# A change to a kernel

A Trainium2 kernel in Tile. Each change is traced through the code before it is run; then its result is given, and at the end why.

## The inputs

From the reference program:

~~~python
D_MODEL = 1024
BATCH = 1
SEQ = 512
DEPTH = 2
CHUNK = 64
N_META = 16
ROPE_THETA = 10000.0
EPS = 1e-6
A_HEADS = 4
A_DK = 128
A_DV = 128
A_CONV = 4
B_HEADS = 4
B_DH = 128
IDX_HEADS = 8
IDX_DIM = 64
TOPK_MAX = 256
TOPK_DIV = 4
Q_BLOCK = 64
D_FF = 2816
FFN_CONV = 3
A_WIDTH = A_HEADS * A_DV
B_WIDTH = B_HEADS * B_DH
IN_SPLITS = (A_HEADS * A_DK, A_HEADS * A_DK, A_WIDTH, A_WIDTH, A_HEADS, A_HEADS,
             B_WIDTH, B_DH, B_DH, IDX_HEADS * IDX_DIM, IDX_DIM, IDX_HEADS)
IN_COLS = sum(IN_SPLITS)
SPLIT_POINTS = tuple(int(c) for c in np.cumsum(IN_SPLITS)[:-1])
kernel_name = "hybrid_gdn_dsa_convffn_meta"
_drawn_inputs = setup_inputs
def setup_inputs(seed: int = 0) -> dict:
    key = jax.random.key(seed)
    ks = jax.random.split(key, 24)
    L, D = DEPTH, D_MODEL
    f32 = jnp.float32
    def nrm(k, shape, scale):
        return jax.random.normal(k, shape, f32) * scale
    def gain(k, shape):
        return 1.0 + nrm(k, shape, 0.02)
    a_init = jax.random.uniform(ks[5], (L, A_HEADS), f32, 1.0, 16.0)
    dt = jnp.exp(jax.random.uniform(ks[6], (L, A_HEADS), f32, math.log(1e-3), math.log(1e-1)))
    return {
        "x": nrm(ks[0], (BATCH, SEQ, D), 1.0),
        "meta_tokens": nrm(ks[1], (N_META, D), 0.5),
        "norm_mix": gain(ks[2], (L, D)),
        "w_in": nrm(ks[3], (L, D, IN_COLS), D ** -0.5),
        "conv_a": nrm(ks[4], (L, A_CONV, 2 * A_HEADS * A_DK + A_WIDTH), 0.5),
        "a_log": jnp.log(a_init),
        "dt_bias": dt + jnp.log(-jnp.expm1(-dt)),
        "a_out_norm": gain(ks[7], (L, A_DV)),
        "q_norm": gain(ks[8], (L, B_DH)),
        "k_norm": gain(ks[9], (L, B_DH)),
        "kidx_norm": gain(ks[10], (L, IDX_DIM)),
        "w_branch_a": nrm(ks[11], (L, A_WIDTH, D), A_WIDTH ** -0.5),
        "w_branch_b": nrm(ks[12], (L, B_WIDTH, D), B_WIDTH ** -0.5),
        "w_gate": nrm(ks[13], (L, D, 2 * D), D ** -0.5),
        "b_gate": nrm(ks[14], (L, 2 * D), 0.1),
        "w_out": nrm(ks[15], (L, D, D), D ** -0.5),
        "norm_ffn": gain(ks[16], (L, D)),
        "w_up": nrm(ks[17], (L, D, 2 * D_FF), D ** -0.5),
        "conv_ffn": nrm(ks[18], (L, FFN_CONV, D_FF), 0.5),
        "w_down": nrm(ks[19], (L, D_FF, D), D_FF ** -0.5),
    }
def setup_inputs(seed=0):
    import zlib
    import numpy as np
    out = dict(_drawn_inputs(seed))
    spreads = {}
    factors = {'a_out_norm': 5.133,
     'q_norm': 8.0,
     'k_norm': 8.0,
     'kidx_norm': 4.836,
     'b_gate': 2.824,
     'norm_ffn': 2.952}
    for name, (base, spread) in spreads.items():
        noise = np.random.default_rng([zlib.crc32(name.encode()), seed]).standard_normal(out[name].shape)
        drawn = base * np.exp(spread * noise) if base else spread * noise
        out[name] = __import__('jax').numpy.asarray(drawn.astype(out[name].dtype))
    for name, factor in factors.items():
        out[name] = (out[name] * factor).astype(out[name].dtype)
    return out
~~~

## The kernel

This version passes the check below. Parts that the changes do not touch are left out, as marked.

~~~python
from contextlib import ExitStack
import numpy as np
import concourse.bacc as bacc
import concourse.bass as bass
import concourse.tile as tile
from concourse import mybir
from concourse.bass_utils import run_bass_kernel_spmd
F32 = mybir.dt.float32
F32R = mybir.dt.float32r
I32 = mybir.dt.int32
AF = mybir.ActivationFunctionType
ALU = mybir.AluOpType
PSUM = bass.MemoryType.PSUM
DRAM = bass.MemoryType.DRAM
L, D, T, NM, SEQ = 2, 1024, 528, 16, 512
KT = D // 128
FF = 2816
FT = FF // 128
EPS = 1e-6
BIG = 1e30
WC = 4
HI = 100000
SEL = -3e38
SP = 5
INV = -2e38
UP = (1, 3, 6, 8, 10, 13)
V_CONVA, V_CONVF, V_BG, V_AON = 0, 48, 114, 130
V_QN, V_KN, V_KI, V_ALOG, V_DT, V_END = 131, 132, 260, 324, 328, 332
C_ID = 0
C_TRI = 128
C_MK = C_TRI + 192
C_LM = C_MK + 128
C_I64 = C_LM + 384
C_M0 = C_I64 + 64
C_END = C_M0 + 144
E_CA, E_SA, E_CI, E_SI = 0, 320, 640, 800
E_TRI = 960
E_TOT = E_TRI + 384
E_SEL = E_TOT + 384
E_END = E_SEL + 384
F_C, F_S, F_END = 0, T, 2 * T
def _rope(dim):
    e = (np.arange(0, dim, 2, dtype=np.float32) / np.float32(dim)).astype(np.float64)
    inv = np.float32(1) / np.power(10000.0, e).astype(np.float32)
    ang = (np.arange(T, dtype=np.float32)[:, None] * inv[None, :]).astype(np.float64)
    return np.cos(ang).astype(np.float32), np.sin(ang).astype(np.float32)
def _tok(t):
    out = np.zeros((128, 5) + t.shape[1:], np.float32)
    out[:, 0] = t[:128]
    for i in range(4):
        out[:, i + 1] = t[NM + 128 * i:NM + 128 * i + 128]
    return out
def _consts():
    c = np.zeros((128, C_END), np.float32)
    e = np.zeros((128, E_END), np.float32)
    p = np.arange(128)
    c[:, C_ID:C_ID + 128] = np.eye(128)
    s, m = p[:, None], p[None, :] % 64
    tri = [(s < 16) & (s <= m), (s < 64) & (s <= m), (s >= 64) & (s - 64 <= m)]
    tot = [(s < 16) & (m >= 0), (s < 64) & (m >= 0), (s >= 64) & (m >= 0)]
    sel = [(s == m) & (m < 16), s == m, s - 64 == m]
    for i in range(3):
        c[:, C_TRI + 64 * i:C_TRI + 64 * i + 64] = tri[i][:, :64]
        e[:, E_TRI + 128 * i:E_TRI + 128 * i + 128] = tri[i]
        e[:, E_TOT + 128 * i:E_TOT + 128 * i + 128] = tot[i]
        e[:, E_SEL + 128 * i:E_SEL + 128 * i + 128] = sel[i]
    r, f = (p % 64)[:, None], np.arange(64)[None, :]
    c[:, C_MK:C_MK + 64] = f < r
    c[:, C_MK + 64:C_MK + 128] = f >= r
    for lv in range(6):
        b = 1 << lv
        c[:, C_LM + 64 * lv:C_LM + 64 * lv + 64] = ((r // (2 * b) == f // (2 * b)) & ((r // b) % 2 == 1)
                                                   & ((f // b) % 2 == 0))
    c[:, C_I64:C_I64 + 64] = r == f
    ca, sa = _rope(128)
    ci, si = _rope(64)
    e[:, E_CA:E_CA + 320] = _tok(ca).reshape(128, -1)
    e[:, E_SA:E_SA + 320] = _tok(sa).reshape(128, -1)
    e[:, E_CI:E_CI + 160] = _tok(ci).reshape(128, -1)
    e[:, E_SI:E_SI + 160] = _tok(si).reshape(128, -1)
    c[:64, C_M0 + NM + 64:C_M0 + 144] = -BIG
    co, so = _rope(128)
    f = np.concatenate([np.concatenate([co.T, co.T], 0), np.concatenate([so.T, -so.T], 0)], 1)
    return c, e, f
AR = 6720
def trunk(tc, a):
    nc = tc.nc
    es = ExitStack()
    with es:
        _trunk(es, tc, nc, a)
def _trunk(es, tc, nc, a):
    pool = lambda n, b, **k: es.enter_context(tc.tile_pool(name=n, bufs=b, **k))
    p1 = pool("p1", 1)
    pw = pool("pw", 2)
    p2 = pool("p2", 2)
    pp = {t: pool("ps_" + t, 2, space=PSUM) for t in "agsx"}
    dr = pool("dr", 1, space=DRAM)
    V, S, G, PE = nc.vector, nc.scalar, nc.gpsimd, nc.tensor
    mul, add, sub, mx, mn = ALU.mult, ALU.add, ALU.subtract, ALU.max, ALU.min
    def sm(shape, name="sm", tag="x"):
        t = pp[tag].tile([128, 512], F32, tag=tag, name=name)
        n = int(np.prod(shape[1:]))
        v = t[:shape[0], :n]
        if len(shape) == 2:
            return v
        names = "abcd"[:len(shape) - 1]
        return v.rearrange("p (%s) -> p %s" % (" ".join(names), " ".join(names)),
                           **{k: s for k, s in zip(names, shape[1:])})
    def acc(tag, n):
        return [pp[tag].tile([128, 512], F32, tag=tag, name="a") for _ in range(n)]
    cst = p1.tile([128, C_END], F32, name="cst")
    gains = p1.tile([128, 16 * L], F32, name="gains")
    hsrc = [a["h0"][:, k, :] for k in range(KT)]
    ident = cst[:, C_ID:C_ID + 128]
    onesr = p1.tile([128, 128], F32R, name="onesr")
    one = p1.tile([128, 1], F32, name="one")
    V.memset(one, 1.0)
    S.activation(onesr, one.to_broadcast([128, 128]), AF.Copy)
    wt = p2.tile([128, T], F32, tag="cv", name="wt", bufs=2)[:, :512]
    V.memset(wt, 0.0)
    wp = sm([128, 512], "wp", "a")
    for i in range(4):
        PE.matmul(wp, wt[:, :128], wt, start=(i == 0), stop=(i == 3))
    def cc(o, n):
        return cst[:, o:o + n]
    vecs = []
    def load_vec(l):
        v = p1.tile([128, V_END], F32, tag="vec", name=f"vec{l}")
        nc.scalar.dma_start(v, a["vec"][l])
        vecs.append(v)
    def rsqrt(y, x, n, E=None):
        E = E or V
        t = p2.tile([128, 16], F32, tag="rt", name="rt", bufs=2)[:y.shape[0], :n]
        if len(y.shape) == 3:
            t = t.rearrange("p (a b) -> p a b", a=y.shape[1])
        E.tensor_scalar(y.bitcast(I32), x.bitcast(I32), -0.5, float(0x5f3759df), op0=mul, op1=add)
        for _ in range(3):
            E.tensor_tensor(t, y, y, op=mul)
            E.scalar_tensor_tensor(t, t, -0.5, x, op0=mul, op1=mul)
            E.scalar_tensor_tensor(y, t, 1.5, y, op0=add, op1=mul)
    class Norm:
        def __init__(self, l, which):
            self.off = 16 * l + 8 * which
            self.x = []
            self.sq = p1.tile([128, T], F32, tag="sqacc", name="sqacc")
        def feed(self, k, hk, t0=0):
            g = gains[:, self.off + k:self.off + k + 1]
            x = p1.tile([128, 2, T], F32R, tag=f"X{k}", name=f"X{k}")
            S.activation(x[:, 0, t0:], hk[:, t0:], AF.Copy, scale=g)
            V.scalar_tensor_tensor(x[:, 1, t0:], hk[:, t0:], g, x[:, 0, t0:].bitcast(F32), op0=mul, op1=sub)
            self.x.append(x)
            if k == 0:
                S.activation(self.sq[:, t0:], hk[:, t0:], AF.Square)
            else:
                t = p2.tile([128, T], F32, tag="th", name="sqt", bufs=2)
                S.activation(t[:, t0:], hk[:, t0:], AF.Square)
                V.tensor_tensor(self.sq[:, t0:], self.sq[:, t0:], t[:, t0:], op=add)
        def stats(self, t0, tag):
            ps = sm([128, 5], "nps", tag)
            st = p1.tile([128, 5], F32, tag="st", name="st", bufs=2)
# ... lines 161 to 165 left out
            ms = p1.tile([128, 5], F32, tag="ms", name="ms", bufs=2)
# ... lines 167 to 170 left out
        def rows(self, after, tag):
            rb = p1.tile([128, T], F32, tag="rb", name="rb")
            b0, b1 = sm([128, 400], "rbp", tag), sm([128, 128], "rbp", tag)
            for i in range(5):
                with tc.issue_after(after[i // 4]):
                    n = NM if i == 0 else 128
                    o = b1 if i == 4 else b0[:, 0 if i == 0 else NM + 128 * (i - 1):][:, :n]
                    PE.matmul(o, self.st[:, i:i + 1].to_broadcast([128, 128]), ident[:, :n], start=True, stop=True)
            with tc.high_priority(HI):
                S.activation(rb[:, :400], b0, AF.Copy)
                S.activation(rb[:, 400:], b1, AF.Copy)
            self.rb = rb
    def weights(src, n):
        return two(stage(src, n), n)
    def stage(src, n):
        w = pw.tile([128, WC * 128], F32, tag="wst", name="wst", bufs=4)[:, :n]
        nc.sync.dma_start(w, src)
        return w
    def two(w, n):
        h = pw.tile([128, WC * 128], F32R, tag="wh", name="wh", bufs=3)[:, :n]
        lo = pw.tile([128, WC * 128], F32R, tag="wl", name="wl", bufs=3)[:, :n]
        with tc.high_priority(HI):
            if len(w.shape) == 3:
                h, lo = [t.rearrange("p (a b) -> p a b", a=w.shape[1]) for t in (h, lo)]
            S.activation(h, w, AF.Copy)
            V.tensor_tensor(lo, w, h.bitcast(F32), op=sub)
        return h, lo
    def spans(t0, halves=False):
        if t0 == NM and not halves:
            return [slice(t0, T)]
        m = (t0 + T) // 4 * 2
        return [slice(t0, m), slice(m, T)]
    def denses(srcs, kts, rhs, t0, tags, halves=False):
# ... lines 204 to 221 left out
    def dense(src, kts, rhs, t0, tag="a", halves=False):
        return denses([src], kts, rhs, t0, [tag], halves)[0]
    def seven(src, ks, ops, sums, X1, X2, C0, C1, C2, first, steps):
        def mm3(o, st, w, c, x):
            for ww, part in ((w[0], 0), (w[0], 1), (w[1], 0)):
                PE.matmul(o, ww[:, c:c + 128], x[:, part], start=st, stop=False, skip_group_check=True)
                st = False
        base, np_ = [0], []
        for k, n in ks:
            np_.append(n)
            base.append(base[-1] + n)
        def run(jobs, w, i, stride, off):
            for o, res, name, blk in jobs:
                for q in range(np_[i]):
                    mm3(o, first(res) if i == 0 and q == 0 else False, w, off * blk + stride * q, ops[base[i] + q][name])
        raw, ss, wa = [], [], []
        def load(i, u):
            k, n = ks[i]
            return stage(src[u][:, k * 128:k * 128 + 256 * n], 256 * n).rearrange("p (q c) -> p q c", q=n)
        def combine(i):
            r = raw[i]
            t12, t34 = [t[:, :256 * np_[i]].rearrange("p (a q c) -> p a q c", a=2, q=np_[i]) for t in sums(i)]
            A = [r[b // 2][:, :, 128 * (b % 2):128 * (b % 2) + 128] for b in range(4)]
            with tc.high_priority(HI):
                V.tensor_tensor(t12[:, 0], A[2], A[3], op=add)
                V.tensor_tensor(t34[:, 0], A[0], A[2], op=sub)
                V.tensor_tensor(t12[:, 1], t12[:, 0], A[0], op=sub)
                V.tensor_tensor(t34[:, 1], A[1], t12[:, 1], op=sub)
            ss.append([t.rearrange("p a q c -> p (a q c)") for t in (t12, t34)])
        top = [load(i, 0) for i in range(2)]
        raw = [[top[i], load(i, 1)] for i in range(2)]
        n = range(len(ks))
        for i in range(2):
            wa.append(two(raw[i][0].rearrange("p q c -> p (q c)"), 256 * np_[i]))
        for i in n:
            if i == 2:
                raw.append([load(2, 0), load(2, 1)])
                wa.append(two(raw[2][0].rearrange("p q c -> p (q c)"), 256 * np_[2]))
            combine(i)
        for i in n:
            run([(X1, "X1", "B11", 0), (C0, 0, "B21", 1)], wa[i], i, 256, 128)
        steps[0]()
        for i in n:
            w = [t.rearrange("p q c -> p (q c)") for t in two(raw[i][1][:, :, 128:], 128 * np_[i])]
            run([(C2, 2, "T4", 0)], w, i, 128, 0)
        for i in n:
            run([(X2, "X2", "T2", 1), (X1, "X1", "T1", 0)], two(ss[i][0], 256 * np_[i]), i, 128, 128 * np_[i])
        steps[1]()
        for i in n:
            run([(C1, 1, "B22", 1), (X2, None, "T3", 0)], two(ss[i][1], 256 * np_[i]), i, 128, 128 * np_[i])
        steps[2]()
    def bc(ap, shape):
        return ap.to_broadcast(shape)
    def layer(l, nm, before=None):
        nonlocal hsrc
        last = l == L - 1
        t0, tq = (NM - 2, 10) if last else (0, 0)
        X = nm.x
        def vc(o, n=1):
            return vecs[l][:, o:o + n]
        Q = lambda i, shape, dt=F32, name=None: p1.tile(shape, dt, tag=f"Q{i}", name=name or f"Q{i}")
        def tokproj(src, cols, tts, banks, before=None, skip=0):
            mms.clear()
            for kk in range(KT):
                if before:
                    before(kk)
                h, lo = weights(src[:, kk * cols:(kk + 1) * cols], cols)
                for w, part in ((h, 0), (h, 1), (lo, 0)):
                    for tt, b in zip(tts, banks):
                        o, c = (0, skip) if tt == 0 else (NM + 128 * (tt - 1), 0)
                        mms.append(PE.matmul(b[:, c:], X[kk][:, part, o:o + 128], w[:, c:],
                                             start=(kk == 0 and w is h and part == 0),
                                             stop=(kk == KT - 1 and w is lo)).ins)
# ... lines 295 to 299 left out
        nm.rows((mms[30], mms[42]), "g")
        st, rb = nm.st, nm.rb
        kq = [Q(i, [128, 8, 4, 64], name=f"kq{i}") for i in range(2)]
        va = Q(2, [128, 2, 8, 2, 64], name="va")
        ar = p1.tile([128, AR], F32, tag="ar", name="ar")
        used = [0]
        def arena(*shape):
            n = int(np.prod(shape))
            o = used[0]
            used[0] += n
            assert used[0] <= AR
            v = ar[:, o:o + n]
            if len(shape) == 1:
                return v
            names = "abcd"[:len(shape)]
            return v.rearrange("p (%s) -> p %s" % (" ".join(names), " ".join(names)), **dict(zip(names, shape)))
# ... lines 316 to 319 left out
        def next_pt():
            npt[0] += 1
            return PT2[npt[0] % 2]
# ... lines 323 to 325 left out
        def aproj(h, ps0=None):
            hh, hp = h // 2, h % 2
            for kind in range(4):
                f = (tq, 0, 0, t0)[kind]
                ps = ps0 if kind == 0 and ps0 else dense(a["w_a"][l, 4 * kind + h], KT, lambda k, part: X[k][:, part], f, "as"[kind % 2])
                cs = p2.tile([128, T + 3], F32, tag="cs", name="cs", bufs=2)
                th = p2.tile([128, T], F32, tag="th", name="th", bufs=2)
                if kind < 3 or f:
                    G.memset(cs[:, :3 + f], 0.0)
                with tc.high_priority(HI):
                    for p, t in ps:
                        V.tensor_tensor(cs[:, 3 + t.start:3 + t.stop], p, rb[:, t], op=mul)
                if kind < 3:
                    cv = p2.tile([128, T], F32, tag="cv", name="cv", bufs=2)
                    cw = V_CONVA + 4 * (4 * kind + h)
                    S.activation(cv, cs[:, 0:T], AF.Copy, scale=vc(cw))
                    for i in range(1, 4):
                        V.scalar_tensor_tensor(cv, cs[:, i:i + T], vc(cw + i), cv, op0=mul, op1=add)
                else:
                    cv = cs[:, 3:3 + T]
                S.activation(th, cv, AF.Tanh, scale=0.5)
                if kind == 3:
                    V.scalar_tensor_tensor(za[:, h], th, 1.0, cv, op0=add, op1=mul)
                else:
                    d0, d1 = ((kq0[:, hp, 3 - hh], kq[hp][:, :, 3 - hh]), (kq0[:, hp, hh], kq[hp][:, :, hh]),
                              (va0[:, hp, hh], va[:, hp, :, hh]))[kind]
                    V.scalar_tensor_tensor(d0[:, :NM], th[:, :NM], 1.0, cv[:, :NM], op0=add, op1=mul)
                    c8 = lambda t: t[:, NM:].rearrange("p (c t) -> p c t", c=8)
                    V.scalar_tensor_tensor(d1, c8(th), 1.0, c8(cv), op0=add, op1=mul)
        aproj(0, ps0)
        ec = Q(9, [128, E_END], name="early")
# ... lines 357 to 366 left out
        ikT = p1.tile([128, 2, SEQ], F32R, tag="ikT", name="ikT")
        iwt = p1.tile([128, 5, 8], F32, tag="iwt", name="iwt")
        ab = p1.tile([128, 5, 8], F32, tag="ab", name="ab")
        ix4 = Q(4, [128, 1536], F32R, name="ix4")
        iqx = ix4[:, :1024].rearrange("p (h a d) -> p h a d", h=8, a=2)
        ss = p1.tile([128, 5, 2], F32, tag="kss", name="kss")
# ... lines 373 to 375 left out
        for tt in range(5):
# ... lines 377 to 381 left out
            jk = p2.tile([128, 128], F32, tag="junk", name="junk", bufs=2)
# ... lines 383 to 389 left out
        kr = p1.tile([128, 5, 2], F32, tag="kr", name="kr")
# ... lines 391 to 393 left out
        def rope_tok(x, y1, y2, c, s):
            sh = list(x.shape)
            c, s = [bc(t[:, :, None, :] if len(t.shape) == 3 else t[:, None, None, :], sh) for t in (c, s)]
            V.tensor_tensor(y1, x, c, op=mul)
            V.tensor_tensor(y2, x, s, op=mul)
            V.tensor_tensor(y1[:, :, 0], y1[:, :, 0], y2[:, :, 1], op=sub)
            V.tensor_tensor(y1[:, :, 1], y1[:, :, 1], y2[:, :, 0], op=add)
        def view(t, o, n, d):
            return t[:, o:o + n * 2 * d].rearrange("p (n a d) -> p n a d", n=n, a=2)
        def knorm(m, r, g):
            V.tensor_tensor(m, m, bc(r, list(m.shape)), op=mul)
            V.tensor_tensor(m, m, bc(g[:, None, :], list(m.shape)), op=mul)
# ... lines 406 to 413 left out
        with tc.issue_after(mms[40]):
            for tt in range(5):
# ... lines 416 to 427 left out
                for u in range(2):
                    PE.transpose(pt[:, u], ip[:, u].rearrange("p a b -> p (a b)").bitcast(F32), ident)
                S.activation(ikT[:, :, 128 * (tt - 1):128 * tt], pt, AF.Copy)
        rq = Q(7, [128, 4, 512], name="rq")
        for i in range(3):
# ... lines 433 to 436 left out
        for i in range(1, 4):
# ... lines 438 to 450 left out
            for h in range(8):
                ps = sm([128, n], "isc")
                for u in range(2):
                    PE.matmul(ps, xT[:, h], ikT[:, u, :n], start=(u == 0), stop=(u == 1))
                rl = next_pt()
                S.activation(rl[:, :n], ps, AF.Relu, scale=float(8 ** -0.5 * 64 ** -0.5))
# ... lines 457 to 466 left out
        sqm = p1.tile([128, 4, NM], F32, tag="sqm", name="sqm")
        qp = sm([128, 4, 4], "qp")
        sqs = []
        def squares(h):
            with tc.issue_after(mms[24]):
                for i in range(4):
                    PE.matmul(qp[:, i, h:h + 1], sqs[h][:, NM + 128 * i:NM + 128 * i + 128], one, start=True, stop=True)
        for h in range(4):
            ps = dense(a["w_bq"][l, h], KT, lambda k, part: X[k][:, part], t0, "sa"[h % 2])
            q = p2.tile([128, T + 3], F32, tag="cs", name="bq", bufs=2)
# ... lines 477 to 481 left out
            sq = p2.tile([128, T], F32, tag="th", name="bqs", bufs=2)
# ... lines 483 to 488 left out
            t2 = p2.tile([128, T], F32, tag="cv", name="bqr", bufs=2)
# ... lines 490 to 495 left out
        qs = p1.tile([128, 4, 4], F32, tag="qs", name="qs")
        qss = p1.tile([128, 4, 4], F32, tag="qss", name="qss")
        s2 = p1.tile([128, 4], F32, tag="s2", name="s2")
        V.scalar_tensor_tensor(s2, st[:, 1:], 1.0 / 128, st[:, 1:], op0=mul, op1=mul)
        V.tensor_tensor(qss, qp, bc(s2[:, :, None], [128, 4, 4]), op=mul)
        V.tensor_scalar(qss, qss, EPS, None, op0=add)
        rsqrt(qs, qss, 16)
        V.scalar_tensor_tensor(qs, qs, 128 ** -0.5, bc(st[:, 1:, None], [128, 4, 4]), op0=mul, op1=mul)
        rbm = bc(rb[:, None, :NM], [128, 4, NM])
        V.tensor_tensor(sqm, sqm, rbm, op=mul)
        V.tensor_tensor(sqm, sqm, rbm, op=mul)
        mq = p1.tile([128, 4, NM], F32, tag="mq", name="mq")
# ... lines 508 to 511 left out
        mqs = p1.tile([64, 1], F32, tag="mqs", name="mqs")
        mqv = p1.tile([64, 1], F32, tag="mqv", name="mqv")
# ... lines 514 to 516 left out
        x = p1.tile([128, 5, 4], F32, tag="sx", name="sx")
        ax = p1.tile([128, 5, 4], F32, tag="sax", name="sax")
        u = p1.tile([128, 5, 4], F32, tag="su", name="su")
        w = p1.tile([128, 5, 4], F32, tag="sw", name="sw")
        lw = p1.tile([128, 5, 4], F32, tag="slw", name="slw")
        gt = p1.tile([128, 5, 4], F32, tag="sg", name="sg")
        be = p1.tile([128, 5, 4], F32, tag="sbe", name="sbe")
        V.tensor_tensor(x, ab[:, :, 0:4], bc(vc(V_DT, 4)[:, None, :], [128, 5, 4]), op=add)
        V.scalar_tensor_tensor(ax, x, -1.0, x, op0=mul, op1=mx)
        S.activation(u, ax, AF.Exp, scale=-1.0)
        V.tensor_scalar(w, u, 1.0, None, op0=add)
        S.activation(lw, w, AF.Ln)
        V.tensor_scalar(ax, w, -1.0, None, op0=add)
        V.tensor_tensor(u, u, ax, op=sub)
        V.reciprocal(w, w)
        V.tensor_tensor(u, u, w, op=mul)
        V.tensor_tensor(lw, lw, u, op=add)
        V.scalar_tensor_tensor(lw, x, 0.0, lw, op0=mx, op1=add)
        ea = p1.tile([128, 4], F32, tag="sea", name="sea")
        S.activation(ea, vc(V_ALOG, 4), AF.Exp)
        V.scalar_tensor_tensor(gt, lw, -1.0, bc(ea[:, None, :], [128, 5, 4]), op0=mul, op1=mul)
        ghl = p1.tile([128, 2, 5, 4], F32R, tag="ghl", name="ghl")
# ... lines 539 to 541 left out
        V.tensor_scalar(be, be, 0.5, 0.5, op0=mul, op1=add)
# ... lines 543 to 549 left out
        dk = p1.tile([128, 3, 9, 2], F32, tag="dk", name="dk")
# ... lines 551 to 557 left out
        egl = p1.tile([128, 9, 4], F32, tag="egl", name="egl")
# ... lines 559 to 561 left out
        ekt = p1.tile([128, 9, 2], F32, tag="ekt", name="ekt")
        V.tensor_tensor(ekt, dk[:, 1], dk[:, 0], op=sub)
        V.tensor_scalar(ekt, ekt, 0.0, None, op0=mn)
# ... lines 565 to 570 left out
        aon = p1.tile([128, 1], F32, tag="aon", name="aon")
# ... lines 572 to 576 left out
        TUW = [[arena(256) for _ in range(2)] for _ in range(3)]
# ... lines 578 to 581 left out
        def part(t, o, names, **k):
            m = int(np.prod(list(k.values())))
            return t[:, o:o + m].rearrange("p (%s) -> p %s" % (names, names), **k)
        flat = lambda t: t.rearrange("p a b -> p (a b)")
        def gdn_pre(tok, tt, chunks, levels):
# ... lines 587 to 593 left out
            ssq = p2.tile([128, 2, g, 2], F32, tag="ssq", name="ssq")
            def tokens(src, name):
                t = sm([128, g, 2, 128], name, "g")
                for c in range(g):
                    for hp in range(2):
                        PE.transpose(t[:, c, hp], flat(src(c, hp)), ident)
                return t
            def sumsq(t, u):
                for c in range(g):
                    for hp in range(2):
                        jk = p2.tile([128, 128], F32, tag="junk", name="junk", bufs=2)
                        S.activation(jk, t[:, c, hp], AF.Square, accum_out=ssq[:, u, c, hp:hp + 1])
# ... lines 606 to 612 left out
            bp = p2.tile([128, g, 2], F32, tag="bp", name="bp")
            V.reciprocal(bp, ssq[:, 0])
            V.scalar_tensor_tensor(bp, bp, 0.25, bet[:, c0:c0 + g], op0=mul, op1=mul)
            sk = p2.tile([128, g, 2], F32, tag="sk", name="sk")
            rsqrt(sk, ssq[:, 0], 2 * g)
            V.tensor_tensor(sk, sk, ssq[:, 0], op=mul)
            R = p1.tile([128, 2, g, 2, 2, 64], F32R, tag="ikT", name="R")
# ... lines 620 to 630 left out
            E = part(gt10, 0, "a b c d", a=2, b=g, c=2, d=64)
# ... lines 632 to 661 left out
            M = part(gt9, 1536 + 256 * (gi % 2), "a b", a=2 * g, b=64)
# ... lines 663 to 668 left out
            U = TUW[1][gi % 2][:, :128 * g].rearrange("p (a b) -> p a b", b=64)
            V.transpose(U, Tm)
            for lv in range(1, levels + 1):
# ... lines 672 to 681 left out
                W = TUW[2][gi % 2][:, :128 * g].rearrange("p (a b) -> p a b", b=64)
# ... lines 683 to 702 left out
        def gdn_scan(n, g, c0, tok, gi, ks, kt_, va4, ub, E1, ssq):
            osb = part(gt9, 1024, "a b c", a=g, b=2, c=128)
            for c in range(g):
                s0 = state[0]
                vv = va4[:, :, c].rearrange("p h a b -> p h (a b)")
                if s0 is not None:
                    pa = sm([128, 4, 128], "scan", "s")
                    for h in range(4):
# ... lines 711 to 716 left out
                s1 = part(gt10, 1024 + 512 * ((c0 + c) % 2), "a b", a=4, b=128)
                if s0 is not None and c0 + c < 8:
                    for h in range(4):
                        S.activation(s1[:, h], s0[:, h], AF.Copy, scale=egl[:, c0 + c, h:h + 1])
# ... lines 721 to 751 left out
        def gdn_out(osb, n, g, c0, tok, gi, ks, kt_, va4, ub, E1, ssq):
            oss = p2.tile([128, g, 2], F32, tag="oss", name="oss")
            for c in range(g):
                for hp in range(2):
                    jk = p2.tile([128, 128], F32, tag="junk", name="junk", bufs=2)
                    S.activation(jk[:, :128], osb[:, c, hp], AF.Square, accum_out=oss[:, c, hp:hp + 1])
            qn = p2.tile([128, g, 2], F32, tag="fq", name="qn")
            V.tensor_scalar(qn, ssq[:, 1], 512 * EPS, None, op0=mul)
            V.scalar_tensor_tensor(oss, oss, 1.0 / 128, qn, op0=mul, op1=add)
            fo = p2.tile([128, g, 2], F32, tag="fo", name="fo")
# ... lines 762 to 767 left out
            for hh in range(2):
                for c in range(g):
                    m = min(n, 64)
                    ts = slice(tok + 64 * c, tok + 64 * c + m)
                    V.scalar_tensor_tensor(za[:, 2 * hh:2 * hh + 2, ts], po[:, c, :, 1 - hh, :m], aon,
                                           za[:, 2 * hh:2 * hh + 2, ts], op0=mul, op1=mul)
        def topk(i):
            sc = masks[i][:, NM:]
            for r in range(16):
                m8 = p2.tile([128, 8], F32, tag="m8", name="m8", bufs=2)
                V.max(m8, sc)
                V.match_replace(sc, m8, sc, SEL)
            V.tensor_scalar(sc, sc, -2.5e38, -BIG, op0=ALU.is_gt, op1=mul)
        oB = Q(5, [128, 4, T], name="oB")
        def attn_meta():
            ps = sm([64, NM], "mlog")
            PE.matmul(ps, mq.rearrange("p h t -> p (h t)"), kT[:, :NM], start=True, stop=True)
            nb = p1.tile([64, 4], F32, tag="mnb", name="mnb")
            V.tensor_reduce(nb[:, 0:1], ps, axis=mybir.AxisListType.X, op=mx, negate=True)
            pm = p1.tile([64, NM], F32, tag="mp", name="mp")
# ... lines 788 to 793 left out
            pts = p1.tile([NM, 64], F32, tag="mpTs", name="mpTs")
# ... lines 795 to 798 left out
        def attn(i):
            n = NM + 128 * (i + 1)
            Pt = Q(7, [128, 4, T], name="Pt")
            mxs = p2.tile([128, 2, 4], F32, tag="mxs", name="mxs")
            nb = p2.tile([128, 4], F32, tag="nb", name="nb")
            sums = p2.tile([128, 4], F32, tag="sums", name="sums")
# ... lines 805 to 848 left out
        hb = p1.tile([128, 16], F32, tag="hb", name="hb")
        G.tensor_scalar(hb, vc(V_BG, 16), 0.5, None, op0=mul)
        def gate(m):
            ps = dense(a["w_gate"][l, m], KT, lambda k, part: X[k][:, part], t0)
            gu = p2.tile([128, T], F32, tag="cv", name="gu", bufs=2)
            gg = p2.tile([128, T], F32, tag="th", name="gg", bufs=2)
            with tc.high_priority(HI):
                for p, t in ps:
                    S.activation(gu[:, t], p, AF.Copy)
                V.tensor_tensor(gu[:, t0:], gu[:, t0:], rb[:, t0:], op=mul)
                S.activation(gg[:, t0:], gu[:, t0:], AF.Tanh, scale=0.5, bias=hb[:, m:m + 1])
            return gg
        tg = []
        for m in range(16):
            gg = gate(m)
            t = dr.tile([128, T], F32, name=f"tg{l}_{m}")
            nc.sync.dma_start(t[:, t0:], gg[:, t0:])
            tg.append(t)
        def split(o, hl):
            for h in range(4):
                S.activation(hl[0][:, h, t0:], o[:, h, t0:], AF.Copy)
                V.tensor_tensor(hl[1][:, h, t0:], o[:, h, t0:], hl[0][:, h, t0:].bitcast(F32), op=sub)
        def reload(m):
            g = p2.tile([128, T], F32, tag="hk", name="gr", bufs=2)
            nc.sync.dma_start(g[:, t0:], tg[m][:, t0:])
            return g
# ... lines 875 to 877 left out
        for m in range(8):
            g = reload(8 + m)
            ps = dense(a["w_br_b"][l, m], 4, lambda k, part: oBs[part][:, k], t0, "x")
            with tc.high_priority(HI):
                for p, t in ps:
                    V.scalar_tensor_tensor(yb[m // 4][:, m % 4, t], g[:, t], 1.0, p, op0=add, op1=mul)
        Y = []
        oAs = [Q(4, [128, 4, T], F32R, name="oAh"), Q(10, [128, 4, T], F32R, name="oAl")]
        split(oA, oAs)
        for m in range(8):
            g = reload(m)
            ps = dense(a["w_br_a"][l, m], 4, lambda k, part: oAs[part][:, k], t0, "agsx"[m % 4])
            y = p2.tile([128, T], F32, tag="cv", name="ya", bufs=2)
            if m % 2 == 0:
                yt = Q((2, 3, 5, 6)[m // 2], [128, 2, 2, T], F32R, name="Y")
            x = yt[:, m % 2]
            for p, t in ps:
                V.scalar_tensor_tensor(y[:, t], g[:, t], 1.0, p, op0=add, op1=mul)
            V.tensor_tensor(y[:, t0:], y[:, t0:], yb[m // 4][:, m % 4, t0:], op=add)
            S.activation(x[:, 0, t0:], y[:, t0:], AF.Copy)
            V.tensor_tensor(x[:, 1, t0:], y[:, t0:], x[:, 0, t0:].bitcast(F32), op=sub)
            Y.append(x)
        nf = Norm(l, 1)
        h1 = []
        nh = (T - t0 + 3) // 4 * 2
        s1, s2 = slice(t0, t0 + nh), slice(T - nh, T)
        xar = p1.tile([128, AR], F32R, tag="ar", name="xar")
        nf.ops, nf.ar = [], xar
        for m0 in range(0, 8, 2):
            hks = []
            for m in range(m0, m0 + 2):
                hk = p2.tile([128, T], F32, tag="hk", name="hk", bufs=2)
                nc.sync.dma_start(hk[:, t0:], hsrc[m][:, t0:])
                hks.append(hk)
            pss = denses([a["w_out"][l, m0 + u] for u in range(2)], KT, lambda k, part: Y[k][:, part], t0,
                         ("ag", "sx")[m0 // 2 % 2])
            for u in range(2):
                hk, m = hks[u], m0 + u
                for p, t in pss[u]:
                    V.scalar_tensor_tensor(hk[:, t], p, 0.5, hk[:, t], op0=mul, op1=add)
                t = dr.tile([128, T], F32, name=f"h{l}_{m}")
                nc.sync.dma_start(t[:, t0:], hk[:, t0:])
                h1.append(t)
                nf.feed(m, hk, t0)
            i = m0 // 2
            xt = xar[:, 2112 * i:] if i < 2 else Q((8, 10)[i - 2], [128, 2112], F32R, name="xq")
            tv = xt[:, :8 * nh].rearrange("p (a b t) -> p a b t", a=4, b=2)
            e, o = hks
            ge, go = [gains[:, nf.off + m0 + u:nf.off + m0 + u + 1] for u in range(2)]
            td = p2.tile([128, T], F32, tag="cv", name="td", bufs=2)
            tt = p2.tile([128, T + 3], F32, tag="cs", name="tt", bufs=2)
            d, f, t3, t2 = td[:, :nh], td[:, nh:2 * nh], tt[:, :nh], tt[:, nh:2 * nh]
            S.activation(f, e[:, s2], AF.Copy, scale=ge)
            V.tensor_tensor(d, e[:, s2], e[:, s1], op=sub)
            V.scalar_tensor_tensor(t3, o[:, s2], go, f, op0=mul, op1=sub)
            V.scalar_tensor_tensor(t2, e[:, s1], ge, t3, op0=mul, op1=add)
            S.activation(tv[:, 0, 0], d, AF.Copy, scale=ge)
            V.scalar_tensor_tensor(tv[:, 0, 1], d, ge, tv[:, 0, 0].bitcast(F32), op0=mul, op1=sub)
            V.scalar_tensor_tensor(f, o[:, s1], go, t2, op0=mul, op1=sub)
            for k, x in ((slice(1, 3), tt[:, :2 * nh].rearrange("p (a t) -> p a t", a=2)), (slice(3, 4), f[:, None])):
                S.activation(tv[:, k, 0], x, AF.Copy)
                V.tensor_tensor(tv[:, k, 1], x, tv[:, k, 0].bitcast(F32), op=sub)
            xe, xo = nf.x[m0:m0 + 2]
            nf.ops.append(dict(B11=xe[:, :, s1], B21=xo[:, :, s1], B22=xo[:, :, s2],
                               T1=tv[:, 0], T3=tv[:, 1], T2=tv[:, 2], T4=tv[:, 3]))
        return nf, h1, t0
    def ffn(l, nf, h1, t0):
        vec = vecs[l]
        last = l == L - 1
        t1 = NM if last else 0
        X = nf.x
        Yf, S7 = [], []
        nh = (T - t1) // 2
        s1, s2 = slice(t1, t1 + nh), slice(t1 + nh, T)
        mh = (T - t0 + 3) // 4 * 2
        z1, z2 = slice(t0, t0 + mh), slice(T - mh, T)
        J0 = FT - 2 * SP
        far = nf.ar
        def extra(p):
            v = lambda t, n: t[:, :2 * n * nh].rearrange("p (a b t) -> p a b t", a=n, b=2)
            if p == 4:
                x6, x7 = [p1.tile([128, 2 * T], F32R, tag=f"X{k}", name=f"FX{k}") for k in (6, 7)]
                return v(x6, 2), v(x7, 1)
            o, e = ((4224, 5280), (0, 1056), (1584, 2640), (3168, 5808))[p]
            return v(far[:, o:], 2), v(far[:, e:], 1)
        def up7(j, cs, uu):
            g = "ga"[j % 2]
            b0, b1 = [sm([128, mh], "a", g) for _ in range(2)]
            b2 = sm([128, mh], "a", "s")
            X1, X2 = [sm([128, mh], "a", "x") for _ in range(2)]
            pu = p1.tile([128, 1024], F32, tag="ikT", name="pu")
            P1, U2, U3 = [pu[:, mh * i:mh * i + mh] for i in range(3)]
            sq = p1.tile([128, 2112], F32, tag="Q9", name="wsum")
            c1, c2 = [cs[:, 2 + z.start:2 + z.stop] for z in (z1, z2)]
            def one():
                S.activation(P1, X1, AF.Copy)
                V.tensor_tensor(c1, b0, P1, op=add)
            def mid():
                V.tensor_tensor(U2, X2, P1, op=add)
                V.tensor_tensor(c2, X1, U2, op=add)
            def end():
                V.tensor_tensor(U3, X2, P1, op=add)
                V.tensor_tensor(c2, c2, b1, op=add)
                V.tensor_tensor(uu[:, z1], b2, U3, op=add)
                V.tensor_tensor(uu[:, z2], X1, U3, op=add)
            seven([a["w_up"][l, 2 * j + u] for u in range(2)], ((0, 2), (4, 2)), nf.ops,
                  lambda i: [sq[:, 1024 * i + 512 * u:1024 * i + 512 * u + 512] for u in range(2)],
                  X1, X2, b0, b1, b2, lambda i: True if i is not None else False, (one, mid, end))
        for j in range(FT):
            if j % 2 == 0:
                yt = p1.tile([128, 4 * T], F32R, tag=f"Q{j // 2}", name=f"F{j // 2}")
            y = yt.rearrange("p (a b t) -> p a b t", a=2, b=2)[:, j % 2]
            ps = None if j in UP else dense(a["w_up"][l, 2 * j], KT, lambda k, part: X[k][:, part], t0, "ga"[j % 2])
            if j == 0:
                nf.stats(t0, "x")
                pu0 = dense(a["w_up"][l, 1], KT, lambda k, part: X[k][:, part], t1, "s")
                nf.rows((mms[12], mms[12]), "x")
            rb = nf.rb
            cs = p2.tile([128, T + 3], F32, tag="cs", name="cs", bufs=2)
            G.memset(cs[:, t0:t0 + 2], 0.0)
            if j in UP:
                uu = p2.tile([128, T], F32, tag="hk", name="uu", bufs=2)
                up7(j, cs, uu)
            if j in UP:
                V.tensor_tensor(cs[:, 2 + t0:2 + T], cs[:, 2 + t0:2 + T], rb[:, t0:], op=mul)
            else:
                for p, t in ps:
                    V.tensor_tensor(cs[:, 2 + t.start:2 + t.stop], p, rb[:, t], op=mul)
            cv = p2.tile([128, T], F32, tag="cv", name="cv", bufs=2)
            cw = V_CONVF + 3 * j
            S.activation(cv[:, t0:], cs[:, t0:T], AF.Copy, scale=vec[:, cw:cw + 1])
            for i in range(1, 3):
                V.scalar_tensor_tensor(cv[:, t0:], cs[:, t0 + i:i + T], vec[:, cw + i:cw + i + 1], cv[:, t0:], op0=mul, op1=add)
            th = p2.tile([128, T], F32, tag="th", name="th", bufs=2)
            S.activation(th[:, t0:], cv[:, t0:], AF.Tanh, scale=0.5)
            V.scalar_tensor_tensor(cv[:, t0:], th[:, t0:], 1.0, cv[:, t0:], op0=add, op1=mul)
            if j in UP:
                V.tensor_tensor(uu[:, t1:], uu[:, t1:], cv[:, t1:], op=mul)
            else:
                ps = pu0 if j == 0 else dense(a["w_up"][l, 2 * j + 1], KT, lambda k, part: X[k][:, part], t1, "sa"[j % 2])
                uu = p2.tile([128, T], F32, tag="hk", name="uu", bufs=2)
                for p, t in ps:
                    V.tensor_tensor(uu[:, t], p, cv[:, t], op=mul)
            if j >= J0:
                ys = yt[:, :8 * nh].rearrange("p (a b t) -> p a b t", a=4, b=2)
                def parts(d, x):
                    S.activation(d[:, :, 0], x, AF.Copy)
                    V.tensor_tensor(d[:, :, 1], x, d[:, :, 0].bitcast(F32), op=sub)
                halves = lambda t: t[:, t1:].rearrange("p (a t) -> p a t", a=2)
                if j % 2 == 0:
                    ue = uu
                    parts(ys[:, 0:1], ue[:, None, s1])
                    t1r = p2.tile([128, T], F32, tag="th", name="t1r", bufs=2)
                    V.tensor_tensor(t1r[:, :nh], ue[:, s2], ue[:, s1], op=sub)
                    parts(ys[:, 3:4], t1r[:, None, :nh])
                else:
                    parts(ys[:, 1:3], halves(uu))
                    V.tensor_tensor(ue[:, s2], uu[:, s2], ue[:, s2], op=sub)
                    V.tensor_tensor(ue[:, s1], ue[:, s2], ue[:, s1], op=add)
                    ye, y4 = extra((j - J0) // 2)
                    parts(ye, halves(ue))
                    V.tensor_tensor(uu[:, s1], uu[:, s1], ue[:, s1], op=sub)
                    parts(y4, uu[:, None, s1])
                    S7.append(dict(B11=ys[:, 0], B21=ys[:, 1], B22=ys[:, 2], T1=ys[:, 3], T2=ye[:, 0], T3=ye[:, 1], T4=y4[:, 0]))
                Yf.append(None)
                continue
            S.activation(y[:, 0, t1:], uu[:, t1:], AF.Copy)
            V.tensor_tensor(y[:, 1, t1:], uu[:, t1:], y[:, 0, t1:].bitcast(F32), op=sub)
            Yf.append(y)
        nn = None if last else Norm(l + 1, 0)
        h2 = []
        seq = [0]
        def bank():
            seq[0] += 1
            return sm([128, 512], "a", "aaggss"[(seq[0] - 1) % 6])
        for m0 in range(0, 8, 2):
            src = [a["w_down"][l, m0 + u] for u in range(2)]
            hks = []
            for u in range(2):
                hk = p2.tile([128, T], F32, tag="hk", name="hk", bufs=2)
                nc.sync.dma_start(hk[:, t1:], h1[m0 + u][:, t1:])
                hks.append(hk)
            wide = last and m0 < 6
            cb = [bank() for _ in range(2 if wide else 4)]
            C = [cb[i // 2][:, nh * (i % 2):nh * (i % 2 + 1)] if wide else cb[i][:, :nh] for i in range(4)]
            X1, X2 = [sm([128, nh], "a", "x") for _ in range(2)]
            begun = set()
            def first(i):
                if i is None or i in ("X1", "X2"):
                    return i is not None
                b = i // 2 if wide else i
                r = b not in begun
                begun.add(b)
                return r
            def strassen():
                tt = p2.tile([128, T], F32, tag="th", name="ts", bufs=2)
                tu = p2.tile([128, T], F32, tag="th", name="tu", bufs=2)
                P1, U4, U3, U2 = tt[:, :nh], tt[:, nh:2 * nh], tu[:, :nh], tu[:, nh:2 * nh]
                def one():
                    S.activation(P1, X1, AF.Copy)
                def mid():
                    V.tensor_tensor(U2, X2, P1, op=add)
                    V.tensor_tensor(U4, X1, U2, op=add)
                def end():
                    V.tensor_tensor(U3, X2, P1, op=add)
                    V.tensor_tensor(U2, X1, U3, op=add)
                def sums(i):
                    if i == 2:
                        t = p1.tile([128, 1024], F32, tag="ikT", name="s5")
                        return t[:, :512], t[:, 512:]
                    return (p2.tile([128, T + 3], F32, tag="cs", name="s12", bufs=2)[:, :512],
                            p2.tile([128, T], F32, tag="cv", name="s34", bufs=2)[:, :512])
                seven(src, [(k, min(2, (FT - k) // 2)) for k in range(J0, FT, 4)], S7, sums, X1, X2, C[0], C[1], C[2], first, (one, mid, end))
                return tt[:, :2 * nh], tu[:, :2 * nh]
            def others(k0):
                kn = min(WC, J0 - k0)
                for u in range(2):
                    w = weights(src[u][:, k0 * 128:(k0 + kn) * 128], kn * 128)
                    for h in range(1 if wide else 2):
                        o = cb[u][:, :2 * nh] if wide else C[2 * u + h]
                        t = slice(t1, T) if wide else (s1, s2)[h]
                        for k in range(kn):
                            for ww, part in ((w[0], 0), (w[0], 1), (w[1], 0)):
                                PE.matmul(o, ww[:, 128 * k:128 * k + 128], Yf[k0 + k][:, part, t],
                                          start=first(2 * u + h) if k == 0 and part == 0 and ww is w[0] else False,
                                          stop=False, skip_group_check=True)
            ks = list(range(0, J0, WC))
            n = len(ks) - 1 if m0 == 0 else 0
            for k0 in ks[:n]:
                others(k0)
            us = strassen()
            tail = last and m0 == 6
            for i, k0 in enumerate(ks[n:]):
                if tail and i == 1:
                    for hk, w in zip(hks, us):
                        V.tensor_tensor(w, w, rb[:, t1:], op=mul)
                        V.scalar_tensor_tensor(hk[:, t1:], w, 0.5, hk[:, t1:], op0=mul, op1=add)
                others(k0)
            for u in range(2):
                hk, m, w = hks[u], m0 + u, us[u]
                if tail:
                    for h, t in enumerate((s1, s2)):
                        x = w[:, nh * h:nh * h + nh]
                        V.tensor_tensor(x, C[2 * u + h], rb[:, t], op=mul)
                        V.scalar_tensor_tensor(hk[:, t], x, 0.5, hk[:, t], op0=mul, op1=add)
                else:
                    if wide:
                        V.tensor_tensor(w, w, cb[u][:, :2 * nh], op=add)
                    else:
                        for h in range(2):
                            x = w[:, nh * h:nh * h + nh]
                            V.tensor_tensor(x, x, C[2 * u + h], op=add)
                    V.tensor_tensor(w, w, rb[:, t1:], op=mul)
                    V.scalar_tensor_tensor(hk[:, t1:], w, 0.5, hk[:, t1:], op0=mul, op1=add)
                if last:
                    for t in (s1, s2) if m == 7 else [slice(NM, T)]:
                        nc.sync.dma_start(a["out"][:, m, t.start - NM:t.stop - NM], hk[:, t])
                else:
                    t = dr.tile([128, T], F32, name=f"g{l}_{m}")
                    nc.sync.dma_start(t, hk)
                    h2.append(t)
                    nn.feed(m, hk)
        return nn, h2
    nc.scalar.dma_start(gains, a["gains"])
    warm = p1.tile([128, 1], F32, name="warm")
    V.memset(warm, 0.0)
    S.activation(warm, warm, AF.Tanh)
    nm = Norm(0, 0)
    def first(k):
        if k == 2:
            nc.scalar.dma_start(cst, a["cst"])
            load_vec(0)
        hk = p1.tile([128, T], F32, tag=f"Q{k}", name="hk")
        nc.sync.dma_start(hk, hsrc[k])
        with tc.high_priority(HI):
            nm.feed(k, hk)
    for l in range(L):
        if l:
            load_vec(l)
        nf, h1, t0 = layer(l, nm, None if l else first)
        nm, hsrc = ffn(l, nf, h1, t0)
def pack(inputs):
    f = lambda n: np.ascontiguousarray(np.asarray(inputs[n]))
    h0 = np.concatenate([f("meta_tokens"), f("x")[0]], 0).T
    out = {"h0": h0.reshape(KT, 128, T).transpose(1, 0, 2)}
    out["cst"], out["early"], out["ropeq"] = _consts()
    def ptok(w):
        return w.reshape(L, KT, 128, -1).transpose(0, 2, 1, 3).reshape(L, 128, -1)
    def pfeat(w):
        k, c = w.shape[1], w.shape[2]
        return w.reshape(L, k // 128, 128, c // 128, 128).transpose(0, 3, 2, 1, 4).reshape(L, c // 128, 128, k)
    w = f("w_in")
    out["w_misc"] = ptok(np.concatenate([w[:, :, 3336:3400], w[:, :, 3400:3408], w[:, :, 2048:2056],
                                         w[:, :, 2568:2696], w[:, :, 2696:2824]], 2))
    out["w_iq"] = ptok(w[:, :, 2824:3336])
    out["w_bq"] = pfeat(w[:, :, 2056:2568])
    out["w_a"] = pfeat(w[:, :, :2048])
    out["w_gate"] = pfeat(f("w_gate"))
    out["w_br_a"] = pfeat(f("w_branch_a"))
    out["w_br_b"] = pfeat(f("w_branch_b"))
    out["w_out"] = pfeat(f("w_out"))
    u = pfeat(f("w_up"))
    out["w_up"] = np.stack([u[:, :FT], u[:, FT:]], 2).reshape(L, 2 * FT, 128, D)
    out["w_down"] = pfeat(f("w_down"))
    vec = np.zeros((L, 128, V_END), np.float32)
    fm = lambda t: t.reshape(L, -1, 128).transpose(0, 2, 1)
    out["gains"] = np.stack([fm(f("norm_mix")), fm(f("norm_ffn"))], 1).transpose(2, 0, 1, 3).reshape(128, 16 * L)
    vec[:, :, V_CONVA:V_CONVA + 48] = f("conv_a").reshape(L, 4, 12, 128).transpose(0, 3, 2, 1).reshape(L, 128, 48)
    vec[:, :, V_CONVF:V_CONVF + 66] = f("conv_ffn").reshape(L, 3, FT, 128).transpose(0, 3, 2, 1).reshape(L, 128, 66)
    vec[:, :, V_BG:V_BG + 16] = fm(f("b_gate"))
    vec[:, :, V_AON] = f("a_out_norm")
    vec[:, :, V_QN] = f("q_norm")
    for o, n in ((V_KN, "k_norm"), (V_KI, "kidx_norm"), (V_ALOG, "a_log"), (V_DT, "dt_bias")):
        t = f(n)
        vec[:, :, o:o + t.shape[1]] = t[:, None, :]
    out["vec"] = vec
    return {k: np.ascontiguousarray(v, dtype=np.float32) for k, v in out.items()}
def kernel(**inputs):
    arrays = pack(inputs)
    nc = bacc.Bacc("TRN2", target_bir_lowering=False, num_devices=1)
    a = {k: nc.dram_tensor(k, v.shape, F32, kind="ExternalInput").ap() for k, v in arrays.items()}
    a["out"] = nc.dram_tensor("out", (128, KT, SEQ), F32, kind="ExternalOutput").ap()
    with tile.TileContext(nc) as tc:
        trunk(tc, a)
    r = run_bass_kernel_spmd(nc, [arrays], core_ids=[0])
    o = np.asarray(r.results[0]["out"])
    return np.ascontiguousarray(o.transpose(2, 1, 0).reshape(1, SEQ, D))
~~~

## The check

Each version is built for the chip and then run in the instruction-level simulator with its race detector on. The run must end, and the outputs must be finite and agree with the reference within bounds. A version can fail by a data race, a semaphore race, a deadlock, NaN or inf, wrong values, a read of memory that it has not written, or a refusal by the build. The simulator fills memory that was never written with NaN and refuses most reads of bytes that still belong to an earlier tile. Tile gives a tile its slot at its first write; tiles of one tag take their slots in the order in which the code first writes them, while other ready work may be reordered; a deadlock over slots is found when the kernel is built.

## Change 1, to the kernel above

~~~diff
--- before.py
+++ after.py
@@ -23,7 +23,7 @@
 SEL = -3e38
 SP = 5
 INV = -2e38
-UP = (1, 3, 6, 8, 10, 13)
+UP = (2, 4, 7, 9, 11, 13)
 V_CONVA, V_CONVF, V_BG, V_AON = 0, 48, 114, 130
 V_QN, V_KN, V_KI, V_ALOG, V_DT, V_END = 131, 132, 260, 324, 328, 332
 C_ID = 0
@@ -998,11 +998,10 @@
             if j in UP:
                 uu = p2.tile([128, T], F32, tag="hk", name="uu", bufs=2)
                 up7(j, cs, uu)
-            if j in UP:
-                V.tensor_tensor(cs[:, 2 + t0:2 + T], cs[:, 2 + t0:2 + T], rb[:, t0:], op=mul)
-            else:
+            if j not in UP:
                 for p, t in ps:
-                    V.tensor_tensor(cs[:, 2 + t.start:2 + t.stop], p, rb[:, t], op=mul)
+                    S.activation(cs[:, 2 + t.start:2 + t.stop], p, AF.Copy)
+            V.tensor_tensor(cs[:, 2 + t0:2 + T], cs[:, 2 + t0:2 + T], rb[:, t0:], op=mul)
             cv = p2.tile([128, T], F32, tag="cv", name="cv", bufs=2)
             cw = V_CONVF + 3 * j
             S.activation(cv[:, t0:], cs[:, t0:T], AF.Copy, scale=vec[:, cw:cw + 1])
@@ -1011,13 +1010,12 @@
             th = p2.tile([128, T], F32, tag="th", name="th", bufs=2)
             S.activation(th[:, t0:], cv[:, t0:], AF.Tanh, scale=0.5)
             V.scalar_tensor_tensor(cv[:, t0:], th[:, t0:], 1.0, cv[:, t0:], op0=add, op1=mul)
-            if j in UP:
-                V.tensor_tensor(uu[:, t1:], uu[:, t1:], cv[:, t1:], op=mul)
-            else:
+            if j not in UP:
                 ps = pu0 if j == 0 else dense(a["w_up"][l, 2 * j + 1], KT, lambda k, part: X[k][:, part], t1, "sa"[j % 2])
                 uu = p2.tile([128, T], F32, tag="hk", name="uu", bufs=2)
                 for p, t in ps:
-                    V.tensor_tensor(uu[:, t], p, cv[:, t], op=mul)
+                    S.activation(uu[:, t], p, AF.Copy)
+            V.tensor_tensor(uu[:, t1:], uu[:, t1:], cv[:, t1:], op=mul)
             if j >= J0:
                 ys = yt[:, :8 * nh].rearrange("p (a b t) -> p a b t", a=4, b=2)
                 def parts(d, x):
@@ -1070,8 +1068,11 @@
                 begun.add(b)
                 return r
             def strassen():
-                tt = p2.tile([128, T], F32, tag="th", name="ts", bufs=2)
-                tu = p2.tile([128, T], F32, tag="th", name="tu", bufs=2)
+                if m0 % 4:
+                    tt = p1.tile([128, 2 * T], F32, tag="ikT", name="tsu")
+                    tt, tu = tt[:, :T], tt[:, T:]
+                else:
+                    tt, tu = [p2.tile([128, T], F32, tag="th", name="tsu", bufs=2) for _ in range(2)]
                 P1, U4, U3, U2 = tt[:, :nh], tt[:, nh:2 * nh], tu[:, :nh], tu[:, nh:2 * nh]
                 def one():
                     S.activation(P1, X1, AF.Copy)
@@ -1083,8 +1084,8 @@
                     V.tensor_tensor(U2, X1, U3, op=add)
                 def sums(i):
                     if i == 2:
-                        t = p1.tile([128, 1024], F32, tag="ikT", name="s5")
-                        return t[:, :512], t[:, 512:]
+                        t = p1.tile([128, 512], F32, tag="s5", name="s5")
+                        return t[:, :256], t[:, 256:]
                     return (p2.tile([128, T + 3], F32, tag="cs", name="s12", bufs=2)[:, :512],
                             p2.tile([128, T], F32, tag="cv", name="s34", bufs=2)[:, :512])
                 seven(src, [(k, min(2, (FT - k) // 2)) for k in range(J0, FT, 4)], S7, sums, X1, X2, C[0], C[1], C[2], first, (one, mid, end))
~~~

### Trace

1. The hunks in order.
 - `UP` becomes `(2, 4, 7, 9, 11, 13)`. This moves which `j` run `up7` (tags "ikT", "Q9", "hk", and banks g or a, s, x).
 - Non-UP first half: a ScalarE copy from PSUM into `cs`, then one VectorE multiply by `rb` for every `j`.
 - Non-UP second half: a ScalarE copy from PSUM into `uu`, then one multiply by `cv` for every `j`.
 - `strassen`: for `m0` 2 and 6, `tt` and `tu` are halves of one "ikT" tile of 2*T floats. For `m0` 0 and 4 they stay on "th".
 - `sums(2)`: a new tag "s5" of 512 floats, split 256 and 256.

2. Does any moved UP index reach data that is gone? The `nf.ops` parts sit in `xar` 0 to 4224, Q8 and Q10, plus X0 to X7.
 - F tiles take Q8 at `j` 16 and Q10 at `j` 20. `wsum` uses Q9, which F takes at `j` 18.
 - `extra(0)` runs at `j` 13 and writes `far` from 4224 (o) and 5280 (e), above the ops. `extra(1)` writes from 0, at `j` 15.
 - The last UP index is still 13, so every operand read comes before its overwrite.

3. Do the banks still turn over? Each pool has two banks.
 - `j` 0: "g" two, "x" one for stats, "s" two for `pu0`, "x" two for rows.
 - `j` 1, now plain: "a" two for the first dense, then "a" again for the second. The second dense needs the ScalarE copies of the first, which need only a `cs` slot.
 - `j` 2, now UP: b0 and b1 in "g", freed by the copies of `j` 0; b2 in "s", freed by the `pu0` copy into `uu`; X1 and X2 in "x", freed by the `rb` copies.
 - `j` 7: "a" for b0 and b1, with `j` 6 on "g" and "s". `j` 13 is as before.
 Each release hangs on an earlier instruction, so no cycle forms.

4. "hk" slots at the pairing: `j` 12 is plain and its `uu` stays alive as `ue`; `j` 13 is UP and takes the other slot. At `j` 14 the slot of 12 is free after `parts(ye, halves(ue))` and the subtraction from `uu`. Two slots suffice.

5. Is `cs` fully written before `cs[:, 2 + t0:2 + T]` is multiplied in place?
 - Layer 0: `spans(0)` gives 0:264 and 264:528, so columns 2 to 530 are written.
 - Layer 1: t0 = 14, m = 542//4*2 = 270, spans 14:270 and 270:528, so columns 16 to 530. `rb[:, 14:]` has 514 columns, which matches.
 - `rb` holds 0:400 and 400:528 from `rows`.
 - UP in layer 1: mh = 258, z1 14:272 and z2 270:528, covering the same range.
 The memset covers t0 and t0+1 only, disjoint from the copies.

6. `uu[:, t1:]`: layer 0 gets 0:264 and 264:528; layer 1 with t1 = 16 gets the single span 16:528, 512 floats, one bank. `cv[:, t1:]` is written from t0. In the UP case `uu` holds z1 and z2, which start at t0 and end at 528. No NaN column is read.

7. Engines and order. A ScalarE Copy from PSUM to fp32 SBUF is legal; the Trainium skill gives ScalarE PSUM reads of any dtype. The following VectorE multiply takes two SBUF inputs on 128 partitions, both starting in quadrant 0, and writes in place with equal indices. The copy and the multiply are on different engines over the same tile bytes, so a tracked dependency orders them. The removed form read PSUM on VectorE; the bank is now released on the ScalarE reads instead, which Tile also tracks. The product is the same fp32 operand pair, so values agree.

8. The new `tt`, `tu` halves: tile width 1056, `tt[:, :528]` and `tt[:, 528:]`. The tuple assignment evaluates both slices of the old `tt` first. With nh = 264, `P1` 0:264, `U4` 264:528, `U3` 528:792, `U2` 792:1056. With nh = 256, each return is 512 wide. `one`, `mid` and `end` write all four parts before `us` is read, so every returned column has a writer.

9. Could "ikT" block itself? It has one slot. For `m0` 2 the prior holder is `pu` of `j` 13, last read in `end`. `sums(2)` no longer asks for "ikT", which would otherwise need a second live tile inside `strassen`: `s5` is written in `combine` and read by `two` through the later weight loops, while `P1` is written at `steps[0]`, so sharing would have been circular. The separate tag removes that. `m0` 6 waits for the `w` reads of `m0` 2, all earlier in code. Layer 1's `ikT` comes after the layer 0 `m0` 6 reads.

10. "th" with feeds: `m0` 0 holds both slots to its `w` reads; `feed(0)` takes none, and `feed(1)` takes the slot of us[0], last read at u = 0. `m0` 2 feeds use free slots. `m0` 4: `feed(4)` takes the slot of us[0], and `feed(5)` a slot that is free after the read of us[1]. No loop.

11. Size of `s5`: the `ks` are (12,2), (16,2), (20,1), since FT-20 = 2 and min(2, 1) = 1. `combine(2)` slices `:256*1`, exactly the 256 given. One slot: `m0` 2's `s5` waits for the two `two` reads of `m0` 0, which are earlier.

12. Space per partition. "ikT" goes 4096 to 4224 bytes and "s5" adds 2048, together 2176. Printed tags:
 - cst 4160, gains 128, onesr 512, vec 1328, sqacc 2112, rb 2112: 10352.
 - X0 to X7 33792, Q0 to Q10 92928, ar 26880, ikT 4224, s5 2048: 159872.
 - pw 8192 + 6144 + 6144 = 20480.
 - p2 cs 4248, cv, th and hk 12672, junk 1024, rt 128: 18072.
 The sum is 208776. Small printed tiles add about 2724 and 416, giving about 211916. Rounding each to 32 bytes adds about 720, near 212640 against about 208 KiB. It fits the printed tags narrowly. Omitted lines (`za`, `kT`, `masks`, `PT2`) may sit in Q tags or the arena, or may be tiles of their own; that cannot be settled, so a refusal remains the open risk.

13. Precision: six Strassen column blocks remain, on other blocks, with the same arithmetic. Selection in layer 1 sees slightly different rounding of the same size.

14. Weighing: no race, stall, unwritten read or value change follows from the printed lines. The riskiest new access is the "ikT" tile carrying `tt` and `tu` across `strassen`, closed by `t = p1.tile([128, 512], F32, tag="s5", name="s5")`. The remaining doubt is the narrow space sum. The forecast is that the version passes.

Verdict before the run: it passes the check (chance of passing: 77 in 100).

### Result

The version passed the check. It also gave the right result on a Trainium2 chip.

## Why change 1 passed

A near version deadlocked:

~~~text
DeadlockException: Deadlock detected!
Tile ar_11666 (needed by I-11667, InstMemset from kernel.py::323) is waiting for a slot of tag 'ar' (without tag= or offset=, a tile's tag is its name) of pool 'p1' (bufs=1); all of that tag's slots are held by xar_5806.
Tile early_11902 (needed by I-11903, InstDMACopy from kernel.py::357) is waiting for a slot of tag 'Q9' of pool 'p1' (bufs=1); all of that tag's slots are held by F9_9193.
Tile etmp_11904 (needed by I-11905, InstDMACopy from kernel.py::361) is waiting for a slot of tag 'Q10' of pool 'p1' (bufs=1); all of that tag's slots are held by F10_9489.
[cut]
~~~

From that version to this one:

~~~diff
--- before.py
+++ after.py
@@ -1085,6 +1085,6 @@
                 def sums(i):
                     if i == 2:
-                        t = p1.tile([128, 2 * T], F32, tag="X5", name="s5")
-                        return t[:, :512], t[:, 512:]
+                        t = p1.tile([128, 512], F32, tag="s5", name="s5")
+                        return t[:, :256], t[:, 256:]
                     return (p2.tile([128, T + 3], F32, tag="cs", name="s12", bufs=2)[:, :512],
                             p2.tile([128, T], F32, tag="cv", name="s34", bufs=2)[:, :512])
~~~

The place most at risk is the slot of `s5`, which every pass of the `m0` loop takes anew. The code decides it: a single-slot tag can be taken again only after its holder's last reader, and that reader must not depend on the taker.

The near version put `s5` on "X5". In layer 0, the pass `m0` 4 ends with `nn.feed(5, hk)`, whose tile `x` takes "X5" and is read by layer 1's projections. At `m0` 6 `sums(2)` wants "X5" again. Its holder goes only when layer 1's projections have run, and they need the feeds 6 and 7, which follow that same `strassen()`.

The printed part of the message does not name `s5` or "X5"; the line that does is likely in the part cut off. Its lines fit: xar_5806, F9_9193 and F10_9489 hold the `S7` parts that the unfinished `m0` 6 still reads, so ar_11666, early_11902 and etmp_11904 of layer 1 wait.

Here `t = p1.tile([128, 512], F32, tag="s5", name="s5")` has a tag that no other printed line uses. Each tile's last readers, the `two(ss[i]...)` calls, end within the pass. 512 floats are exactly two sums of 256 for `(20, 1)`.

The trace in hindsight. Step 11 decided it: one private slot, freed by the `two` reads of the earlier pass, with 256 columns per sum; step 9 closed "ikT" the same way. Neither considered a tag that `nn.feed` retakes, which is how the near version fell.

Step 3's ""s" two for `pu0`" is false in layer 1: `spans(16)` gives one span, so one bank; two is right in layer 0. The bank argument stands.

Step 12's named tiles do add to 211916 bytes, under about 208 KiB. Its padding was an estimate and the left-out tiles were unknown; the successful build settles that doubt. Step 13's "on other blocks" holds for five of the six: 13 is in both lists. The check also settles step 13's rounding concern for these inputs.

To carry over. When a scratch tile inside a loop gets another tag, list every other tile of that tag over the whole loop, and check that no pass hands the slot to a tile read only after the loop while a later pass needs that slot again (here `nn.feed` on "X5").
